# A change to a kernel

A Trainium2 kernel in raw Bass for eight cores. Each change is traced through the code before it is run; then its result is given, and at the end why.

## The inputs

From the reference program:

~~~python
D_MODEL = 2048
BATCH = 4
SEQ = 4096
DEPTH = 2
GRID_W = 64
CTX_LEN = 256
HEAD_DIM = 128
AXIS_DIM = HEAD_DIM // 2
ATT_Q_HEADS = 12
ATT_KV_HEADS = 4
ATT_GROUPS = ATT_Q_HEADS // ATT_KV_HEADS
ATT_WIDTH = ATT_Q_HEADS * HEAD_DIM
KV_WIDTH = ATT_KV_HEADS * HEAD_DIM
AUX_WIDTH = D_MODEL - ATT_WIDTH
AUX_GROUPS = 4
AUX_GROUP_DIM = AUX_WIDTH // AUX_GROUPS
CONV_WIDTH = 3
POOL_WINDOWS = (2, 4, 8, 16)
WINDOW = 128
Q_BLOCK = 128
BAND = Q_BLOCK + 2 * WINDOW
ROPE_THETA = 10000.0
FFN_HIDDEN = -(-8 * D_MODEL // (3 * 256)) * 256
N_MOD = 6
EPS = 1e-6
NEG_INF = -1e30
ATT_SCALE = HEAD_DIM ** -0.5
IN_WIDTHS_AB = (ATT_WIDTH, KV_WIDTH, KV_WIDTH, AUX_WIDTH, AUX_WIDTH, AUX_WIDTH)
IN_WIDTHS_CD = (ATT_WIDTH, KV_WIDTH, KV_WIDTH, AUX_WIDTH)
kernel_name = "hybrid_prefix_dit_block"
def setup_inputs(seed: int = 0) -> dict:
    key = jax.random.key(seed)
    keys = iter(jax.random.split(key, 64))
    f32 = jnp.float32
    def nrm(shape, scale):
        return jax.random.normal(next(keys), shape, f32) * scale
    def gain(n):
        return jnp.ones((n,), f32) + nrm((n,), 0.02)
    d_in_ab = sum(IN_WIDTHS_AB)
    d_in_cd = sum(IN_WIDTHS_CD)
    inp = {}
    inp['x'] = nrm((BATCH, SEQ, D_MODEL), 1.0)
    inp['c'] = nrm((BATCH, D_MODEL), 1.0)
    inp['ctx'] = nrm((BATCH, CTX_LEN, D_MODEL), 1.0)
    inp['c_ctx'] = nrm((D_MODEL,), 1.0)
    inp['l0_norm1_g'] = gain(D_MODEL)
    inp['l0_w_mod'] = nrm((D_MODEL, N_MOD * D_MODEL), 0.5 * D_MODEL ** -0.5)
    inp['l0_b_mod'] = nrm((N_MOD * D_MODEL,), 0.02)
    inp['l0_w_in'] = nrm((D_MODEL, d_in_ab), D_MODEL ** -0.5)
    inp['l0_q_norm_g'] = gain(HEAD_DIM)
    inp['l0_k_norm_g'] = gain(HEAD_DIM)
    inp['l0_conv_w'] = nrm((CONV_WIDTH, AUX_WIDTH), CONV_WIDTH ** -0.5)
    inp['l0_w_out'] = nrm((D_MODEL, D_MODEL), D_MODEL ** -0.5)
    inp['l0_norm2_g'] = gain(D_MODEL)
    inp['l0_w_gate'] = nrm((D_MODEL, FFN_HIDDEN), D_MODEL ** -0.5)
    inp['l0_w_up'] = nrm((D_MODEL, FFN_HIDDEN), D_MODEL ** -0.5)
    inp['l0_w_down'] = nrm((FFN_HIDDEN, D_MODEL), FFN_HIDDEN ** -0.5)
    inp['l1_norm1_g'] = gain(D_MODEL)
    inp['l1_w_mod'] = nrm((D_MODEL, N_MOD * D_MODEL), 0.5 * D_MODEL ** -0.5)
    inp['l1_b_mod'] = nrm((N_MOD * D_MODEL,), 0.02)
    inp['l1_w_in'] = nrm((D_MODEL, d_in_cd), D_MODEL ** -0.5)
    inp['l1_q_norm_g'] = gain(HEAD_DIM)
    inp['l1_k_norm_g'] = gain(HEAD_DIM)
    inp['l1_sink'] = nrm((ATT_Q_HEADS,), 0.5)
    inp['l1_pool_w'] = nrm((AUX_GROUPS, AUX_GROUP_DIM, AUX_GROUP_DIM), AUX_GROUP_DIM ** -0.5)
    inp['l1_pool_scale'] = gain(AUX_WIDTH)
    inp['l1_w_out'] = nrm((D_MODEL, D_MODEL), D_MODEL ** -0.5)
    inp['l1_norm2_g'] = gain(D_MODEL)
    inp['l1_w_gate'] = nrm((D_MODEL, FFN_HIDDEN), D_MODEL ** -0.5)
    inp['l1_w_up'] = nrm((D_MODEL, FFN_HIDDEN), D_MODEL ** -0.5)
    inp['l1_w_down'] = nrm((FFN_HIDDEN, D_MODEL), FFN_HIDDEN ** -0.5)
    inp['final_norm_g'] = gain(D_MODEL)
    return inp
~~~

## The kernel

This version passes the check below. Parts that the changes do not touch are left out, as marked.

~~~python
# ... lines 1 to 3 stand in the diff
import concourse.mybir as mybir
from concourse.bass_utils import run_bass_kernel_spmd
F32 = mybir.dt.float32
BF16 = mybir.dt.bfloat16
AF = mybir.ActivationFunctionType
ALU = mybir.AluOpType
D = 2048
KD = 16
S = 4096
LC = 256
HD = 128
NQH = 12
NKV = 4
FF = 5632
EPS = 1e-6
ATT_SCALE = HD ** -0.5
NOWN = 2176
NT = NOWN + LC
NALL = S + LC
NKT = NALL // 128
XBLK = [(0, 512), (512, 512), (1024, 512), (1536, 512), (2048, 384),
        (2432, 512), (2944, 512), (3456, 512), (3968, 384)]
XPAD = [512, 512, 512, 512, 388, 512, 512, 512, 384]
QBLK = XBLK[:5]
# ... lines 28 to 37 left out
V_CONV = _o + 16
# ... lines 39 to 41 left out
V_SEL = _o + 76
# ... lines 43 to 49 left out
class Slot:
    __slots__ = ("name", "w", "rs", "const", "lo", "hi", "over", "wt", "ws")
    def __init__(self, name):
# ... lines 53 to 56 left out
        self.lo = self.hi = None
        self.over = []
        self.wt = -1
        self.ws = None
class Sched:
    def __init__(self, nc):
        self.nc = nc
        self.q = {e: [] for e in ("pe", "act", "dve", "pool", "sp")}
        self.esem = {e: nc.alloc_semaphore("es_" + e) for e in ("pe", "act", "dve")}
        self.ecnt = {e: 0 for e in self.esem}
        self.waited = {e: {} for e in self.q}
# ... lines 68 to 72 left out
    def _wait(self, eng, tok):
# ... lines 74 to 79 left out
        if self.waited[eng].get(k, 0) >= val:
            return
        self.waited[eng][k] = val
        self.q[eng].append(("wait", sem, val))
    def _deps(self, eng, reads, writes):
        for s in reads:
            for o in s.over:
                assert o.wt <= s.wt, ("stale read", s.name, o.name)
            self._wait(eng, s.w)
            if s.ws:
                for tok in s.ws.values():
                    self._wait(eng, tok)
        for s in writes:
            if s.ws is not None:
# ... lines 94 to 98 left out
    def _mark(self, tok, reads, writes):
# ... lines 100 to 104 left out
        for s in writes:
            if s.ws is not None:
                s.ws[id(sem)] = tok
# ... lines 108 to 111 left out
    def late(self, q, out, in_, key, reads, writes, n=24):
        if not self.plan:
            self.held.append((self.nop + n, (q, out, in_, key, reads, writes)))
# ... lines 115 to 131 left out
    def op(self, eng, fn, reads=(), writes=()):
        if self.plan:
            return
        self.nop += 1
        self._flush(reads, writes)
        self._deps(eng, reads, writes)
        self.ecnt[eng] += 1
        tok = (self.esem[eng], self.ecnt[eng])
        self.q[eng].append(("op", fn, self.esem[eng]))
        self._mark(tok, reads, writes)
    def dma(self, q, out, in_, key, reads=(), writes=()):
# ... lines 143 to 146 left out
    def _dma(self, q, out, in_, key, reads=(), writes=()):
        if key not in self.dsem:
            self.dsem[key] = [self.nc.alloc_semaphore("ds_" + key), 0]
# ... lines 150 to 156 left out
    def finish(self):
        while self.held:
            self._dma(*self.held.popleft()[1])
        for o in self.esem:
            if self.ecnt[o] > 0:
                self._wait("sp", (self.esem[o], self.ecnt[o]))
        for ent in self.dsem.values():
            if ent[1]:
                self._wait("sp", (ent[0], ent[1]))
# ... lines 166 to 192 left out
class Side:
# ... lines 194 to 196 left out
    def add(self, gen):
        self.q.append(gen)
# ... lines 199 to 206 left out
    def drain(self):
        while self.step():
            pass
    def weave(self, main, rate, start=0.0):
        self.credit = -start
        for w in main:
            self.credit += rate * (1.0 if w is None else w)
# ... lines 214 to 219 left out
def build_program():
    nc = bass.Bass("TRN2", target_bir_lowering=False)
    sc = Sched(nc)
# ... lines 223 to 237 left out
    waux = din("w_aux", [4, 6, 128, 1024])
# ... lines 239 to 244 left out
    aux_d = dscr("aux", [4, 128, NT], BF16)
    u_d = dscr("ud", [128, 17, 512], BF16)
    hT_d = dscr("hT", [KD, 128, NT], F32)
    hn_d = dscr("hn", [KD, 128, NT], BF16)
    xn_d = dscr("xn1", [KD, 128, NT], BF16)
    wo_d = dscr("wo1", [4, 128, 8192], BF16)
    ARENA = 53208
    arena = nc.alloc_sbuf_tensor("arena", [128, ARENA], F32)
    slots = []
    class Region:
        def __init__(self, at):
            self.at = at
        def take(self, name, words, parts=1):
            at = self.at
            self.at += words * parts
            assert self.at <= ARENA, (name, self.at)
            ss = []
            for i in range(parts):
                s = Slot(f"{name}{i}")
                s.lo, s.hi = at + i * words, at + (i + 1) * words
                for o in slots:
                    if o.lo < s.hi and s.lo < o.hi:
                        s.over.append(o)
                        o.over.append(s)
                ss.append(s)
            slots.extend(ss)
            return arena[:, at:at + words * parts], ss
    def bf(ap):
        return ap.bitcast(BF16)
    def v3(ap, a):
        return ap.rearrange("p (a b) -> p a b", a=a)
    R = Region(0)
    cb, (s_cb,) = R.take("cb", NCB // 2)
    cb = bf(cb)
    vecs, (s_vecs,) = R.take("vecs", NV)
    dvc, (s_dvc,) = R.take("dvc", 36)
    dvm, s_dvm = R.take("dvm", 32, 12)
    scvp, (s_scvp,) = R.take("scvp", 256)
    scvp = v3(bf(scvp), 16)
    mst, (s_mst,) = R.take("mst", 512)
    one32, (s_one32,) = R.take("one32", 128)
    NRING = 3
    ringa, s_ring = R.take("ring", 4096, NRING)
    ring = [bf(ringa[:, 4096 * i:4096 * (i + 1)]) for i in range(NRING)]
    s_quad = [[[[Slot(f"quad{i}{w}{a}{b}") for b in range(2)] for a in range(2)] for w in range(2)]
              for i in range(NRING)]
    BASE = R.at
    R = Region(BASE)
    xnA, s_xnA = [], []
    for b in range(5):
        a, (s_,) = R.take(f"xnA{b}", 16 * XPAD[b] // 2)
        xnA.append(v3(bf(a), 16))
        s_xnA.append(s_)
    p1 = R.at
    XG, s_XG = R.take("XG", 1024, 9)
    XG = [XG[:, 1024 * i:1024 * (i + 1)] for i in range(9)]
    p2 = R.at
    R2 = Region(p1)
    csA, s_csA = R2.take("csA", NT, 2)
    p3 = R2.at
    zb, (s_zall,) = R2.take("zb", 2440)
    gcS, s_gcS = R2.take("gcS", 512, 2)
# ... lines 307 to 312 stand in the diff
            a, s = R.take(pre + nm, w, k)
            o[nm] = [a[:, w * i:w * (i + 1)] for i in range(k)]
            if h:
                o[nm] = [bf(x) for x in o[nm]]
            o["s_" + nm] = s
        return o
    RA = Region(p2)
    TA = tset(RA, (("ko", 2, 256, 1), ("vb", 2, 256, 1), ("rs", 1, 512, 0), ("ta", 2, 512, 0), ("sqn", 5, 256, 1),
                   ("cs1", 4, 512, 0), ("tr", 1, 512, 0), ("tk", 2, 512, 0), ("t5", 1, 512, 0), ("sqh", 2, 256, 1),
                   ("kn", 2, 256, 1)))
    TX = tset(Region(p2 + 1024), (("tr", 1, 512, 0), ("tk", 1, 512, 0), ("ko", 2, 256, 1), ("kn", 1, 256, 1)), "x")
    TQ = {k: TA[k] + TX.get(k, []) for k in TA}
    TK = dict(TA, tk=TA["tk"] + [mst], s_tk=TA["s_tk"] + [s_mst])
    SQ = [list(TA["sqn"]), list(TA["s_sqn"])]
    at_ta = p2 + 256 * 4 + 512
    for i in range(4):
        a, s = Region(at_ta + 256 * i).take(f"sqx{i}", 256)
        SQ[0].append(bf(a))
        SQ[1] += s
    assert s[0].hi == at_ta + 1024 and TA["s_ta"][0].lo == at_ta and TA["s_ta"][1].hi == at_ta + 1024
    def place(off, name, words, parts=1, half=False):
        a, s = Region(BASE + off).take(name, words, parts)
        o = [a[:, words * i:words * (i + 1)] for i in range(parts)]
        return ([bf(x) for x in o] if half else o), s
    assert p1 - BASE == 19488 and p3 - BASE == 24352 and p2 - BASE == 28704
# ... lines 338 to 341 left out
    for i, off in ((0, 29216), (1, 4352)):
        a, s_qa[i] = Region(BASE + off).take(f"qa{i}_", 256, 16)
        qa[i] = v3(bf(a), 16)
    hnst, s_hnst = place(8448, "hnst", 1024, 2, True)
    hnst = [v3(x, 4) for x in hnst]
    a, s_Xb = Region(BASE + 10496).take("Xb", 512, 16)
    Xb = v3(a, 16)
    TBs = tset(Region(BASE + 24352), (("tA", 2, 512, 0), ("rs", 1, 512, 0), ("ta", 2, 512, 0), ("sq", 2, 512, 0),
# ... lines 350 to 355 left out
    a, s_Pw = Region(BASE + 33312).take("Pw", 256, 10)
    Pw = [bf(a[:, 1280 * i:1280 * (i + 1)]) for i in range(2)]
# ... lines 358 to 371 left out
    class FSet:
        def __init__(self, pre, T, hn, X, aT, S, tmp, hb, sqf):
            self.T, H = T, T // 2
            self.H = H
            def many(nm, w, offs, half=False):
                o, ss = [], []
                for i, off in enumerate(offs):
                    (x,), (y,) = place(off, f"{pre}{nm}{i}_", w, 1, half)
# ... lines 380 to 444 left out
    banks = [pairs[i // 2][:, (i % 2) * 512:(i % 2 + 1) * 512] for i in range(8)]
    s_bank = [Slot(f"bank{i}") for i in range(8)]
    s_dram = {}
    def sd(name):
        if name not in s_dram:
            s_dram[name] = Slot("d_" + name)
            s_dram[name].ws = {}
        return s_dram[name]
    class WStream:
# ... lines 454 to 473 left out
        def take(self, src, reads=()):
            if sc.plan:
                self.items.append((src, reads))
                return 0
            u = self.used
            self.used += 1
            self.pump()
            assert u < self.loaded, "ring too short for what is held"
            return self.slot.pop(u)
        def release(self, i):
            if sc.plan:
                return
            self.free.append(i)
            self.pump()
    ws = WStream()
    def w16(u, n=512):
        return ring[u][:, 0:16 * n].rearrange("p (k n) -> p k n", k=16)
    ones = cb[:, C_ONES:C_ONES + 128]
    rotm = cb[:, C_ROT:C_ROT + 128]
    def vcol(c, n=1):
        return vecs[:, c:c + n]
# ... lines 495 to 502 left out
    def mm(e, out, lhsT, rhs, start, stop):
        return e.matmul(out, lhsT=lhsT, rhs=rhs, start=start, stop=stop)
    def mod_gen(l, p, bk=7):
        for t in range(4):
            u = ws.take(W[l]["mod"][4 * p + t])
            wt = w16(u)
            wb = banks[bk]
            def f1(e, wt=wt, wb=wb):
                for kk in range(4):
                    for g in range(4):
                        k = 4 * kk + g
                        ins = mm(e, wb[32 * g:32 * g + 32, :], scvp[:, k, :], wt[:, k, :], kk == 0, kk == 3)
# ... lines 515 to 520 left out
            def f2(e, wb=wb):
                for cc in range(4):
                    ins = mm(e, wb[:, 2 * cc:2 * cc + 2], mst[:, 128 * cc:128 * cc + 128], vcol(V_SEL, 2), True, True)
# ... lines 524 to 569 left out
        for (lo, hi, j) in segs:
# ... lines 571 to 573 left out
    def apply2(l, pb_, c, segs, ta, s_ta, dst, s_dst, eng="act"):
        for (lo, hi, j) in segs:
# ... lines 576 to 619 left out
    def head_item(u, cc, T, src, s_src, c0, n, gcol, cs, s_cs, store, first=False, last=False, wsrc=None, post=None):
# ... lines 621 to 627 left out
        ko, s_ko = ix(T, "ko", h)
        t5, s_t5 = ix(T, "t5", h)
        def proj():
            pbk.append(next_bank())
            pb = pbk[0]
            if first:
                u[0] = ws.take(wsrc)
            wt = w16(u[0])
            def f(e):
                for k in range(KD):
                    ins = mm(e, banks[pb][:, 0:n], wt[:, k, cc * 128:cc * 128 + 128], src[:, k, c0:c0 + n],
                             k == 0, k == KD - 1)
                return ins
# ... lines 641 to 643 left out
        def s1():
            pb = pbk[0]
# ... lines 646 to 656 left out
        def s2b():
            pb = pbk[0]
# ... lines 659 to 679 left out
    def tok_item(u, T, src, s_src, c0, store, first=False, last=False, wsrc=None, post=None):
        v = vcount[0]
        vcount[0] += 1
        bk = []
        vb, s_vb = ix(T, "vb", v)
        def proj():
# ... lines 686 to 688 left out
            wt = w16(u[0])
            def f(e):
                for k in range(KD):
                    ins = mm(e, banks[bk[0]][:, :], src[:, k, c0:c0 + 128], wt[:, k, :], k == 0, k == KD - 1)
                return ins
# ... lines 694 to 721 left out
    def norm0_gen(i):
# ... lines 723 to 733 left out
        if i == 0:
            for c in range(KD):
                src, ss = xc(c)
                apply1(0, 1, c, segs0(b), src, ss, TA["rs"][0], TA["s_rs"][0], src, ss)
            for t in range(4):
                yield
                for c in range(4 * t, 4 * t + 4):
                    apply2(0, 0, c, segs0(b), *xc(c), xnA[tgt][:, c, :], s_xnA[tgt])
# ... lines 742 to 745 left out
        for c in range(KD + 1):
            if c < KD:
                src, ss = xc(c)
                apply1(0, 1, c, segs0(b), src, ss, TA["rs"][0], TA["s_rs"][0], *ix(TA, "ta", c))
            if c > 0:
                apply2(0, 0, c - 1, segs0(b), *ix(TA, "ta", c - 1), xnA[tgt][:, c - 1, :], s_xnA[tgt])
# ... lines 752 to 756 left out
    def load_csA():
        for t in range(2):
            sc.dma("sp", csA[:, NT * t:NT * (t + 1)], rope[t, :, 0:NT], key=f"csA{t}", writes=[s_csA[t]])
    def stage_a0(side):
# ... lines 761 to 776 left out
        for i, b in enumerate(order0):
            a, n = XBLK[b]
            tgt = i if b > 4 else b
            def pre(i=i):
                side.drain()
# ... lines 782 to 788 left out
            for h in range(NKV):
                it = head_item(uk, h, TK, xnA[tgt], [s_xnA[tgt]], 0, n, DC_QG + 1,
                               (cs[0][:, 0:n], cs[1][:, 0:n]), s_cs,
                               (kT_d[0][h, :, a:a + n], sd(f"kT0_{h}_{b}")),
# ... lines 793 to 798 left out
            for t in range(nt):
                vi.append(tok_item(uv, TA, xnA[tgt], [s_xnA[tgt]], t * 128, vstore(0, a // 128 + t),
# ... lines 801 to 803 left out
        side.drain()
        items = []
        for t in range(3):
            u = [0]
            for hh in range(4):
                for b in range(5):
                    a, n = QBLK[b]
                    h = 4 * t + hh
                    items.append(head_item(u, hh, TQ, xnA[b], [s_xnA[b]], 0, n, DC_QG,
                                           (csA[:, a:a + n], csA[:, NT + a:NT + a + n]), s_csA,
                                           (q_d[0][h, :, a:a + n], sd(f"q0_{b}")),
                                           first=(hh == 0 and b == 0), last=(hh == 3 and b == 4),
                                           wsrc=W[0]["win"][t]))
        nq = len(items)
        conv_items(items)
        for t in range(4):
            def keep(t=t):
                u = ws.take(W[1]["wout"][t])
                sc.dma("sp", wo_d[t], ring[u], key="wo1", reads=[s_ring[u]], writes=[sd(f"wo{t}")])
                ws.release(u)
            items[(12, 32, 52, nq + 7)[t]]["pre"] = keep
        items[nq + 6]["pre"] = lambda: stage_b0(side, 0)
# ... lines 826 to 838 stand in the diff
                    u[0] = ws.take(waux[c])
                    if c == 0:
                        sc.op("dve", lambda e: e.memset(zb[:, :], 0.0), writes=[s_zall])
                wt = w16(u[0], 384)
                o = (1, 2, 0)[which - 1] * 128 if which else 0
                def g(e):
                    for k in range(KD):
                        ins = mm(e, banks[bk[0]][:, 0:n], wt[:, k, o:o + 128], xnA[b][:, k, 0:n], k == 0, k == KD - 1)
                    return ins
                sc.op("pe", g, reads=[s_ring[u[0]], s_xnA[b]], writes=[s_bank[bk[0]]])
                if last:
# ... lines 850 to 856 stand in the diff
                gi = b % 2
                def A1():
                    sc.op("act", lambda e: e.activation(out=gcS[gi][:, 0:n], in_=banks[bk[0]][:, 0:n], func=AF.Copy),
                          reads=[s_bank[bk[0]]], writes=[s_gcS[gi]])
                items.append(dict(proj=f, s1=A1))
                f2, bk2, n2 = aproj(c, 2, b, False, False)
                def A2():
                    for (lo, hi, zc) in zcols(b):
                        sc.op("dve", lambda e, lo=lo, hi=hi, zc=zc: e.tensor_tensor(
                            out=zb[:, zc:zc + hi - lo], in0=banks[bk2[0]][:, lo:hi], in1=gcS[gi][:, lo:hi], op=ALU.mult),
# ... lines 867 to 899 stand in the diff
        i = 0
        while i < len(flat):
            g = [flat[i]]
            if gs == 2 and i + 1 < len(flat) and units[flat[i + 1][0]]["N"] == units[flat[i][0]]["N"]:
                g.append(flat[i + 1])
            groups.append(g)
            i += len(g)
        NG = len(groups)
        LA = len(S) // gs - 1
        LP = 1 if gs == 2 else 2
        first_g, last_g = {}, {}
        for gi, g in enumerate(groups):
            for ui, ti in g:
                first_g.setdefault(ui, gi)
                last_g[ui] = gi
# ... lines 915 to 922 left out
        cnt = [0, 0, 0]
        def nxt(k, bufs, sl):
            b = cnt[k] % len(bufs)
            cnt[k] += 1
# ... lines 927 to 968 left out
        def qk(gi):
            for k, (ui, ti) in enumerate(groups[gi]):
                un = units[ui]
                n = un["N"]
                out = banks[sb(gi, k)][:, 0:n]
                if un.get("a"):
                    out = out.rearrange("p (a b) -> p a b", a=un["a"])
                sc.op("pe", lambda e, un=un, ti=ti, out=out: mm(e, out, un["tiles"][ti][0], un["q"], True, True),
                      reads=un["kvs"] + un["qs"], writes=[s_bank[sb(gi, k)]])
# ... lines 978 to 994 left out
        def pv(gi):
            for k, (ui, ti) in enumerate(groups[gi]):
                un = units[ui]
                n = un["N"]
                ob = O[ui % 2]
                sc.op("pe", lambda e, un=un, ti=ti, k=k, n=n, ob=ob: mm(
                    e, banks[ob][:, 0:n], un["tiles"][ti][1], P(gi, k, n), ti == 0, ti == len(un["tiles"]) - 1),
                    reads=un["kvs"] + [s_P[gi % 4]], writes=[s_bank[ob]])
# ... lines 1003 to 1011 left out
        def fin(ui):
            un = units[ui]
# ... lines 1014 to 1037 left out
        for ui, un in enumerate(units):
# ... lines 1039 to 1064 left out
    def band_gen(units, S, O, DB):
        NU, LA = len(units), len(S) - 1
        def qk(si):
            un = units[si // 5]
            bk = S[si % len(S)]
            def f(e):
                for (k, lo, hi) in un["qk"][si % 5]:
                    ins = mm(e, banks[bk][:, lo:hi], k, un["q"][:, lo:hi], True, True)
                return ins
# ... lines 1074 to 1102 left out
        def pv(h, j):
            un = units[h]
# ... lines 1105 to 1107 left out
            def f(e):
                for (v, lo, hi) in un["pv"][k]:
                    ins = e.matmul(banks[ob][:, lo:hi], lhsT=v, rhs=p[:, lo:hi], start=j == 0, stop=j == 4,
                                   skip_group_check=True)
                return ins
# ... lines 1113 to 1121 left out
        def out(h):
            un = units[h]
# ... lines 1124 to 1128 left out
        for h, un in enumerate(units):
# ... lines 1130 to 1158 left out
    def load_qa(l, p, part=None):
        b = ORD[l][p]
        a, n = QBLK[b]
        i = (p + l) % 2
        qrd = [sd(f"q0_{b}")] if l == 0 else [sd(f"q1x_{t}_{si}") for t in range(2) for si, (x, y) in enumerate(SPL0[t])
                                              if a < TB[t][0] + y and TB[t][0] + x < a + n]
        for t in range(3 if part != 1 else 0):
            sc.dma("sp", qa[i][:, 4 * t:4 * t + 4, 0:n], q_d[l][4 * t:4 * t + 4, :, a:a + n].rearrange("h p n -> p h n"),
                   key=f"qa{i}{t}", reads=qrd, writes=s_qa[i][4 * t:4 * t + 4])
        if l == 0 and part != 0:
            sc.dma("sp", qa[i][:, 12:16, 0:n], aux_d[:, :, a:a + n].rearrange("h p n -> p h n"),
                   key=f"qa{i}3", reads=[sd(f"aux_{b}")], writes=s_qa[i][12:16])
# ... lines 1171 to 1173 left out
    def load_Xb(l, p, only=None):
        b = ORD[l][p]
        a, n = QBLK[b]
        for g in range(4) if only is None else (only,):
            if l == 0:
                src = xB[b][g].rearrange("p (c n) -> p c n", c=4)[:, :, 0:n]
                rd = []
            else:
                src = hT_d[4 * g:4 * g + 4, :, a:a + n].rearrange("c p n -> p c n")
                rd = hslots(a, n, "L0")
            sc.dma("sp", Xb[:, 4 * g:4 * g + 4, 0:n], src, key=f"Xb{g}", reads=rd, writes=s_Xb[4 * g:4 * g + 4])
# ... lines 1185 to 1191 left out
    def norm2_gen(l, p, nblk, cost=0.7, eng="act"):
        b = ORD[l][p]
        for c in range(KD + 1):
            if c < KD:
                apply1(l, 4, c, oseg(b), Xb[:, c, :], s_Xb[c], TBs["rs"][0], TBs["s_rs"][0], *ix(TBs, "ta", c))
            if c > 0:
                d = c - 1
                h = (d // 4) % 2
                apply2(l, 3, d, oseg(b), *ix(TBs, "ta", d), hnst[h][:, d % 4, :], s_hnst[h], eng)
                if d % 4 == 3:
                    hn_store(l, b, d)
            if p + 1 < nblk and c > 0 and c % 4 == 0:
                load_Xb(l, p + 1, c // 4 - 1)
            yield cost
    def wout_gen(l, p, nblk, F, prev, ahead=0, last=False, mid=None):
        b = ORD[l][p]
        a, n = QBLK[b]
# ... lines 1209 to 1214 left out
        def square(d):
# ... lines 1216 to 1219 left out
            else:
                sc.op("dve", lambda e: e.tensor_tensor(out=sq[:, 0:n], in0=Xb[:, d, 0:n], in1=Xb[:, d, 0:n],
                                                       op=ALU.mult), reads=[s_Xb[d]], writes=[s_sq])
        def add(d):
            if d > 0:
                sq, s_sq = ix(TBs, "sq", d)
                sc.op("dve", lambda e: e.tensor_tensor(out=acc[:, 0:n], in0=acc[:, 0:n], in1=sq[:, 0:n], op=ALU.add),
                      reads=[s_acc, s_sq], writes=[s_acc])
        for t in range(4):
            u = ws.take(W[0]["wout"][t]) if l == 0 else ws.take(wo_d[t], [sd(f"wo{t}")])
            wt = w16(u)
            for c in range(4):
                dch = 4 * t + c
                bk = F[dch % len(F)]
                if last and t == 0 and c == 0:
                    for c_ in range(4):
                        def f0(e, wt=wt, c=c_, bk=F[c_]):
                            for k in list(range(8)) + list(range(12, 16)):
                                ins = mm(e, banks[bk][:, 0:n], wt[:, k, c * 128:c * 128 + 128], qa[i][:, k, 0:n],
                                         k == 0, False)
                            return ins
                        sc.op("pe", f0, reads=[s_ring[u]] + s_qa[i][0:8] + s_qa[i][12:16], writes=[s_bank[F[c_]]])
# ... lines 1242 to 1245 left out
                for kq in range(4) if not (last and t == 0) else ():
                    def f(e, wt=wt, c=c, kq=kq, bk=bk):
                        for k in range(4 * kq, 4 * kq + 4):
                            ins = mm(e, banks[bk][:, 0:n], wt[:, k, c * 128:c * 128 + 128], qa[i][:, k, 0:n],
                                     k == 0, k == KD - 1)
                        return ins
                    sc.op("pe", f, reads=[s_ring[u]] + s_qa[i][4 * kq:4 * kq + 4], writes=[s_bank[bk]])
                    if kq == 0:
# ... lines 1254 to 1256 left out
                    if kq == 3 and dch > 0:
                        square(dch - 1)
                    if kq == 2 and dch > 1:
                        add(dch - 2)
                    if kq < 3:
                        yield 1.0
                if last and t == 0:
                    def f1(e, wt=wt, c=c, bk=bk):
                        for k in range(8, 12):
                            ins = mm(e, banks[bk][:, 0:n], wt[:, k, c * 128:c * 128 + 128], qa[i][:, k, 0:n],
                                     False, k == 11)
                        return ins
                    sc.op("pe", f1, reads=[s_ring[u]] + s_qa[i][8:12], writes=[s_bank[bk]])
# ... lines 1270 to 1273 left out
                if c == 3:
                    ws.release(u)
                for (lo, hi, j) in oseg(b):
                    sc.op("dve", lambda e, dch=dch, lo=lo, hi=hi, j=j, bk=bk: e.scalar_tensor_tensor(
                        out=Xb[:, dch, lo:hi], in0=banks[bk][:, lo:hi], scalar=mcol(l, j, 2, dch),
                        in1=Xb[:, dch, lo:hi], op0=ALU.mult, op1=ALU.add),
                        reads=[s_bank[bk], s_mod(l, 2), s_Xb[dch]], writes=[s_Xb[dch]])
                if c == 3:
                    sc.late("sp", hT_d[4 * t:4 * t + 4, :, a:a + n].rearrange("c p n -> p c n"),
                            Xb[:, 4 * t:4 * t + 4, 0:n], f"hs{t}", s_Xb[4 * t:4 * t + 4], [sd(f"hm{l}_{b}")], 60)
                yield 1.0 if len(F) > 1 else 1.3
        if p + 2 < nblk:
            load_qa(l, p + 2)
        square(KD - 1)
        yield 1.0 if l == 0 else 3.0
        add(KD - 2)
        add(KD - 1)
        yield 1.0 if l == 0 else 3.0
        bk = F[0]
        sc.op("pe", lambda e: mm(e, banks[bk][:, 0:n], one32[:, :], acc[:, 0:n], True, True),
              reads=[s_acc, s_one32], writes=[s_bank[bk]])
        rstd(n, bk, TBs["rs"][0][:, 0:n], TBs["s_rs"][0])
        yield 1.5
    def wout_last(side, l, p, nblk, prev):
# ... lines 1298 to 1304 stand in the diff
        side.add(norm2_gen(l, p, nblk, 2.0))
    def stage_b0(side, step=1):
        kvl = [(p, g) for p in range(5) for g in range(NKV)]
        def kv_load(k):
            if k >= len(kvl):
                return
            b, g = kvl[k]
            i = k % 2
            sc.dma("sp", kvb[i][:, 0:NALL], kT_d[0][g], key=f"kv{i}k",
                   reads=[sd(f"kT0_{g}_{x}") for x in range(9)], writes=[s_kvb[i]])
            sc.dma("sp", kvb[i][:, NALL:2 * NALL], v_d[0][g].rearrange("p t d -> p (t d)"), key=f"kv{i}v",
                   reads=[sd(f"v0_{t}") for t in range(NKT)] + [s_kvb[i]], writes=[s_kvb[i]])
        if step == 0:
            kv_load(0)
# ... lines 1319 to 1326 stand in the diff
            q, s_q = qa[p % 2], s_qa[p % 2]
            new = []
            for g in range(NKV):
                k = NKV * p + g
                kv = kvb[k % 2]
# ... lines 1332 to 1341 stand in the diff
                                        out=q[:, h, 0:n], outs=[s_q[h]], hook=hook if h == 3 * g else None))
                else:
                    sl = s_q[3 * g:3 * g + 3]
                    new.append(dict(q=q[:, 3 * g:3 * g + 3, 0:128], qs=sl, N=384, a=3, tiles=tiles, kvs=kvs,
                                    out=q[:, 3 * g:3 * g + 3, 0:128], outs=sl, hook=hook))
                    for h in range(3 * g, 3 * g + 3):
# ... lines 1348 to 1366 stand in the diff
                sc.dma("sp", dst[:, :, 0:256], kT_d[1][:, :, NOWN:NT].rearrange("g p n -> p g n"), key="kc1",
                       reads=[sd("kT1_1")], writes=[s_])
            else:
                sc.dma("sp", dst[:, :, :].rearrange("p g (t d) -> p g t d", t=2),
                       v_d[1][:, :, 17:19, :].rearrange("g p t d -> p g t d"), key="vc1",
                       reads=[sd("v1_17"), sd("v1_18")], writes=[s_])
        load_ub(0)
        kw_load(0)
        load_qa(1, 0)
    def win(b):
        j0 = 4 * b
        return j0, max(j0 - 1, 0), min(j0 + 4, 16)
    def load_ub(b):
        if b < 4:
            j0, lo, hi = win(b)
            sc.dma("sp", ub[:, 0:hi - lo + 1, :], u_d[:, lo:hi + 1, :], key="ub",
                   reads=[sd(f"u_{t}") for t in range(lo, hi + 1)], writes=[s_ub])
    def kw_load(b):
        if b < 4:
# ... lines 1386 to 1388 left out
            sc.dma("sp", kw[i][:, :, 0:128 * nb], kT_d[1][:, :, 128 * lo:128 * (hi + 1)].rearrange("g p n -> p g n"),
                   key=f"kw{i}", reads=[sd("kT1_0")] + ([sd("kT1_1")] if b > 1 else []), writes=[s_kw[i]])
            sc.dma("sp", vw[i][:, :, 0:128 * nb].rearrange("p g (t d) -> p g t d", d=128),
                   v_d[1][:, :, lo:hi + 1, :].rearrange("g p t d -> p g t d"), key=f"vw{i}",
                   reads=[sd(f"v1_{t}") for t in range(lo, hi + 1)], writes=[s_vw[i]])
    def stage_b1(side):
        def pool_gen(b, F=(6, 7)):
            j0, lo, hi = win(b)
            i = (b + 1) % 2
            for g in range(4):
                b0, b1 = F[g % 2], F[(g + 1) % 2]
                def f(e, g=g, b0=b0):
                    for qt in range(4):
                        jt = j0 + qt
                        rels = [r for r in (-1, 0, 1) if lo <= jt + r <= hi]
                        for ii, r in enumerate(rels):
                            wh = 3 if (jt == 0 and r == 0) else (r + 1)
                            bm = cb[:, C_BM + (g * 4 + wh) * 128:C_BM + (g * 4 + wh + 1) * 128]
                            ins = mm(e, banks[b0][:, qt * 128:(qt + 1) * 128],
                                     ub[:, jt + r - lo, g * 128:(g + 1) * 128], bm, ii == 0, ii == len(rels) - 1)
                    return ins
                sc.op("pe", f, reads=[s_ub, s_cb], writes=[s_bank[b0]])
                pi = g % 2
                sc.op("act", lambda e, pi=pi, b0=b0: e.activation(out=pls[pi][:, :], in_=banks[b0][:, :], func=AF.Copy),
                      reads=[s_bank[b0]], writes=[s_pls[pi]])
                yield
                sc.op("pe", lambda e, g=g, pi=pi, b1=b1: mm(e, banks[b1][:, :], cb[:, C_PW + g * 128:C_PW + (g + 1) * 128],
                                                     pls[pi][:, :], True, True),
                      reads=[s_pls[pi], s_cb], writes=[s_bank[b1]])
                sc.op("dve", lambda e, g=g, b1=b1: e.tensor_scalar(out=qa[i][:, 12 + g, :], in0=banks[b1][:, :],
                                                            scalar1=vcol(V_PSC + g), scalar2=None, op0=ALU.mult),
                      reads=[s_bank[b1], s_vecs], writes=[s_qa[i][12 + g]])
                yield 1.5
            load_ub(b + 1)
        load_Xb(1, 0)
        load_qa(1, 1)
        steps = [iter(())]
# ... lines 1426 to 1432 left out
        for b in range(4):
# ... lines 1434 to 1436 left out
            for h in range(NQH):
# ... lines 1438 to 1449 left out
                def begin(b=b):
                    side.drain()
                    if b > 1:
                        steps[0] = norm2_gen(1, b - 2, 4)
                    side.add(beside(pool_gen(b), steps[0], 7))
                def start(b=b):
                    kw_load(b + 1)
                    if b > 0:
                        side.add(wout_gen(1, b - 1, 4, (6, 7), steps[0]))
                units.append(dict(q=q[:, h, :], s_q=s_qa[1 - i][h], lo=0 if j0 else 128, qk=parts(kt, kc1),
                                  pv=parts(vt, vc1), kvs=[s_kc1, s_vc1, s_kw[i], s_vw[i]], sink=dcol(DC_SINKE + h),
                                  rate=(0.2, 1.4, 1.55, 1.55)[b], hooks=[(-3, begin), (6, start)] if h == 0 else []))
        side.weave(band_gen(units, (0, 1, 2), (3, 4), 5), 1.0)
        side.drain()
        wout_last(side, 1, 3, 4, norm2_gen(1, 2, 4))
# ... lines 1465 to 1496 left out
    def ffn_gen(l, tb, loads, after=None):
# ... lines 1498 to 1500 left out
        H, N = fs.H, fs.N
        hn, s_hn, X, s_X, S, s_S, tmp, s_tmp = fs.hn, fs.s_hn, fs.X, fs.s_X, fs.S, fs.s_S, fs.tmp, fs.s_tmp
# ... lines 1503 to 1535 left out
        def unit(u, wh, ui, f0, sums):
# ... lines 1537 to 1556 left out
            pb = [banks[i][:, 0:N] for i in (a, b, c)]
# ... lines 1558 to 1560 left out
            def prod(A, sA, B, sB, out, s_out, start):
                def f(e):
                    for k in range(8):
                        ins = e.matmul(out, lhsT=A[:, k, :], rhs=B[k], start=start and k == 0, stop=k == 7,
                                       skip_group_check=True)
                    return ins
                sc.op("pe", f, reads=[sA] + sB, writes=[s_out])
# ... lines 1568 to 1623 left out
                        def f():
                            if len(us_) < jj + 2:
                                us_.append(ws.take(W[l]["wgu"][half * 11 + jj + 1]))
                            ssum(us_[jj + 1], 0, m)
# ... lines 1628 to 1658 left out
        for half in range(2):
# ... lines 1660 to 1671 left out
            def add():
                if pend:
                    o, so, a, b = pend.pop(0)
                    sc.op("dve", lambda e: e.tensor_tensor(out=accf[:, a:b], in0=accf[:, a:b], in1=o, op=ALU.add),
                          reads=[s_accf, so], writes=[s_accf])
            for t in range(8):
                u = ws.take(W[l]["wd"][half * 8 + t])
                wt = ring[u][:, 0:5632].rearrange("p (f n) -> p f n", f=22)
                for c2 in range(2):
# ... lines 1681 to 1683 left out
                    for si, (a, b) in enumerate(spl):
                        bk = q[0] % 4
                        q[0] += 1
                        def f(e, a=a, b=b, bk=bk, c2=c2, wt=wt):
                            for f_ in range(22):
                                ins = mm(e, banks[bk][:, 0:b - a], wt[:, f_, c2 * 128:c2 * 128 + 128], aT[f_][:, a:b],
                                         f_ == 0, f_ == 21)
                            return ins
# ... lines 1692 to 1739 left out
        for si, (a, b) in enumerate(spl):
# ... lines 1741 to 1747 left out
            for t in range(8):
                u = ws.take(W[l]["wd"][8 + t])
                wt = ring[u][:, 0:5632].rearrange("p (f n) -> p f n", f=22)
                for c2 in range(2):
# ... lines 1752 to 1756 left out
                    def f(e, a=a, b=b, bk=bk, c2=c2, wt=wt):
                        for f_ in range(22):
                            ins = mm(e, banks[bk][:, 0:b - a], wt[:, f_, c2 * 128:c2 * 128 + 128], aT[f_][:, a:b],
                                     f_ == 0, f_ == 21)
                        return ins
# ... lines 1762 to 1797 left out
    def norm1_gen(tb):
# ... lines 1799 to 1802 left out
        for g in range(KD // w):
            for si, (a, b) in enumerate(SPL0[tb]):
                n = b - a
                segs = [(0, n, 0)]
                if tb == 1 and b > NOWN - c0:
                    m = max(NOWN - c0 - a, 0)
                    segs = ([(0, m, 0)] if m else []) + [(m, n, 1)]
# ... lines 1810 to 1812 left out
        cnt = [0]
        def compute(p, X, s_X):
            g, a, b, segs = p[3:]
# ... lines 1816 to 1849 left out
    def load_xn1(g):
        T = TB[0][1]
        sc.dma("sp", xn1[0][g], xn_d[2 * g:2 * g + 2, :, 0:T].rearrange("c p n -> p c n"),
               key=f"xn1{g}", reads=[sd(f"xn1_{g}")], writes=[s_xn1[0][g]])
    def a1_items(side, tb):
# ... lines 1855 to 1876 left out
        for which in range(2):
# ... lines 1878 to 1897 left out
        items[0]["pre"] = pre if tb == 0 else (lambda: (side.drain(), pre()))
# ... lines 1899 to 1901 left out
    def body():
        hcount[0] = vcount[0] = bcount[0] = 0
        side = Side()
# ... lines 1905 to 1910 left out
        side.drain()
# ... lines 1912 to 1915 left out
        side.drain()
# ... lines 1917 to 1920 left out
        side.drain()
        side.add(paced(final_gen(), 6.0))
        side.weave(ffn_gen(1, 1, {}), 1.0)
        side.drain()
    sc.plan = True
    body()
    sc.plan = False
# ... lines 1928 to 1998 left out
def _tiles(w, kp, n):
    w = np.asarray(w, np.float32)
    K, N = w.shape
# ... lines 2002 to 2021 left out
def kernel(**inp):
# ... lines 2023 to 2032 left out
    for core in range(8):
# ... lines 2034 to 2061 left out
        cw = np.asarray(inp["l0_conv_w"], f32)
        if mirror:
            cw = cw[::-1]
# ... lines 2065 to 2069 left out
        cv = np.zeros((128, 16, 2), f32)
# ... lines 2071 to 2084 left out
    for core in range(8):
# ... lines 2086 to 2092 left out
~~~

## The check

Each version is built for the chip and then run in the instruction-level simulator with its race detector on. The run must end, and the outputs must be finite and agree with the reference within bounds. A version can fail by a data race, a semaphore race, a deadlock, NaN or inf, wrong values, a read of memory that it has not written, or a refusal by the build. The simulator fills memory that was never written with NaN and refuses most reads of bytes that still belong to an earlier tile.

## Change 1, to the kernel above

~~~diff
--- before.py
+++ after.py
@@ -1,3 +1,4 @@
+import itertools
 import numpy as np
 from collections import deque
 import concourse.bass as bass
@@ -307,6 +308,12 @@
     gcS = [gcS[:, 512 * i:512 * i + 512] for i in range(2)]
     cvt, (s_cvt,) = R2.take("cvt", 512)
     assert R2.at <= p2
+    sv, (s_sv,) = Region(BASE + 28336).take("sv", 20)
+    (zb2, (s_zb2,)), (cvt2, (s_cvt2,)) = (Region(BASE + o).take(nm, w) for o, nm, w in
+                                          ((25376, "zb2", 1420), (27820, "cvt2", 512)))
+    gcB, s_gcB = Region(BASE + 26796).take("gcB", 512, 2)
+    koB, s_koB = Region(BASE + 28448).take("koB", 256, 2)
+    koB = [bf(koB[:, 256 * i:256 * (i + 1)]) for i in range(2)]
     def tset(R, spec, pre=""):
         o = {}
         for nm, k, w, h in spec:
@@ -826,13 +833,12 @@
         for _ in pipe(items):
             pass
     def conv_items(items):
-        zseg = {4: [(0, 128, 2049), (128, 384, 2179), (384, 385, 2177)]}
         cnt = [0, 0]
         u = [0]
         def aproj(c, which, b, first, last):
             bk = []
             cnt[0] += 1
-            n = QBLK[b][1] + (1 if b == 4 and which else 0)
+            n = 512
             def f():
                 bk.append(next_bank())
                 if first:
@@ -850,7 +856,7 @@
                     ws.release(u[0])
             return f, bk, n
         def zcols(b):
-            return zseg.get(b, [(0, 512, 1 + 512 * b)])
+            return [(0, 512, 1 + 512 * b)]
         for c in range(4):
             def gcu(b, c=c):
                 f, bk, n = aproj(c, 1, b, b == 0, False)
@@ -867,33 +873,95 @@
                             reads=[s_bank[bk2[0]], s_gcS[gi]], writes=[s_zall])
                 items.append(dict(proj=f2, s1=A2))
             def gb(b, c=c):
-                f, bk, n = aproj(c, 0, b, False, b == 4)
+                f, bk, n = aproj(c, 0, b, False, b == 1)
                 p = cnt[1]
                 cnt[1] += 1
                 a = QBLK[b][0]
                 def A():
-                    cw = V_CONV + 3 * c
-                    for (lo, hi, zc) in zcols(b)[:2]:
-                        m = hi - lo
-                        o = cvt[:, lo:hi]
-                        sc.op("dve", lambda e, o=o, zc=zc, m=m: e.tensor_scalar(
-                            out=o, in0=zb[:, zc:zc + m], scalar1=vcol(cw + 1), scalar2=None, op0=ALU.mult),
-                            reads=[s_zall, s_vecs], writes=[s_cvt])
-                        for d, w in ((-1, 0), (1, 2)):
-                            sc.op("dve", lambda e, o=o, zc=zc, m=m, d=d, w=w: e.scalar_tensor_tensor(
-                                out=o, in0=zb[:, zc + d:zc + d + m], scalar=vcol(cw + w), in1=o,
-                                op0=ALU.mult, op1=ALU.add), reads=[s_zall, s_vecs, s_cvt], writes=[s_cvt])
+                    m = 512 - 2 * b
+                    taps(zb, s_zall, 1 + 512 * b, m, c, cvt, s_cvt)
                     ko, sko = ix(TA, "ko", p)
-                    sc.op("dve", lambda e: e.tensor_tensor(out=ko[:, 0:n], in0=banks[bk[0]][:, 0:n], in1=cvt[:, 0:n],
+                    sc.op("dve", lambda e: e.tensor_tensor(out=ko[:, 0:m], in0=banks[bk[0]][:, 0:m], in1=cvt[:, 0:m],
                                                            op=ALU.mult),
                           reads=[s_bank[bk[0]], s_cvt], writes=[sko])
-                    sc.late("sp", aux_d[c, :, a:a + n], ko[:, 0:n], f"{sko.name}", [sko], [sd(f"aux_{b}")])
+                    if b == 1:
+                        sc.op("act", lambda e: e.activation(out=sv[:, 5 * c:5 * c + 2], in_=banks[bk[0]][:, 510:512],
+                                                            func=AF.Copy), reads=[s_bank[bk[0]]], writes=[s_sv, s_bank[bk[0]]])
+                        sc.op("act", lambda e: e.activation(out=sv[:, 5 * c + 2:5 * c + 5], in_=zb[:, 1022:1025],
+                                                            func=AF.Copy), reads=[s_zall], writes=[s_sv])
+                    sc.late("sp", aux_d[c, :, a:a + m], ko[:, 0:m], f"{sko.name}", [sko], [sd(f"aux_{b}")])
                 items.append(dict(proj=f, s1=A))
             gcu(0)
-            for b in range(1, 5):
-                gcu(b)
-                gb(b - 1)
-            gb(4)
+            gcu(1)
+            gb(0)
+            gb(1)
+    def taps(z, s_z, zc, m, c, cv, s_cv, lo=0):
+        cw = V_CONV + 3 * c
+        o = cv[:, lo:lo + m]
+        sc.op("dve", lambda e: e.tensor_scalar(out=o, in0=z[:, zc:zc + m], scalar1=vcol(cw + 1), scalar2=None,
+                                               op0=ALU.mult), reads=[s_z, s_vecs], writes=[s_cv])
+        for d, w in ((-1, 0), (1, 2)):
+            sc.op("dve", lambda e, d=d, w=w: e.scalar_tensor_tensor(
+                out=o, in0=z[:, zc + d:zc + d + m], scalar=vcol(cw + w), in1=o, op0=ALU.mult, op1=ALU.add),
+                reads=[s_z, s_vecs, s_cv], writes=[s_cv])
+    def conv_gen(bk):
+        segs = {2: [(0, 512, 3)], 3: [(0, 512, 515)], 4: [(0, 128, 1027), (128, 384, 1157), (384, 385, 1155)]}
+        cnt = [0]
+        sc.op("dve", lambda e: e.memset(zb2[:, :], 0.0), writes=[s_zb2])
+        pb = banks[bk]
+        for c in range(4):
+            u = ws.take(waux[c])
+            wt = w16(u, 384)
+            def prod(which, b, n):
+                for kq in range(4):
+                    def f(e, kq=kq, wt=wt):
+                        for k in range(4 * kq, 4 * kq + 4):
+                            ins = mm(e, pb[:, 0:n], wt[:, k, 128 * which:128 * which + 128], xnA[b][:, k, 0:n],
+                                     k == 0, k == KD - 1)
+                        return ins
+                    sc.op("pe", f, reads=[s_ring[u], s_xnA[b]], writes=[s_bank[bk]])
+                    if kq < 3:
+                        yield 1.0
+            def conv(b):
+                n, a = QBLK[b][1], QBLK[b][0]
+                for lo, hi, zc in segs[b][:2]:
+                    taps(zb2, s_zb2, zc, hi - lo, c, cvt2, s_cvt2, lo)
+                ko, sko = koB[cnt[0] % 2], s_koB[cnt[0] % 2]
+                cnt[0] += 1
+                sc.op("dve", lambda e: e.tensor_tensor(out=ko[:, 0:n], in0=pb[:, 0:n], in1=cvt2[:, 0:n], op=ALU.mult),
+                      reads=[s_bank[bk], s_cvt2], writes=[sko])
+                sc.late("sp", aux_d[c, :, a:a + n], ko[:, 0:n], f"{sko.name}", [sko], [sd(f"aux_{b}")])
+            sc.op("act", lambda e, c=c: e.activation(out=zb2[:, 0:3], in_=sv[:, 5 * c + 2:5 * c + 5], func=AF.Copy),
+                  reads=[s_sv], writes=[s_zb2])
+            for b in (2, 3, 4):
+                n = QBLK[b][1] + (b == 4)
+                yield from prod(1, b, n)
+                g, s_g = gcB[:, 512 * (b % 2):512 * (b % 2) + n], s_gcB[b % 2]
+                sc.op("act", lambda e, g=g, n=n: e.activation(out=g, in_=pb[:, 0:n], func=AF.Copy),
+                      reads=[s_bank[bk]], writes=[s_g])
+                yield 1.3
+                yield from prod(2, b, n)
+                for lo, hi, zc in segs[b]:
+                    sc.op("dve", lambda e, lo=lo, hi=hi, zc=zc, g=g: e.tensor_tensor(
+                        out=zb2[:, zc:zc + hi - lo], in0=pb[:, lo:hi], in1=g[:, lo:hi], op=ALU.mult),
+                        reads=[s_bank[bk], s_g], writes=[s_zb2])
+                yield 1.3
+                if b == 2:
+                    taps(zb2, s_zb2, 1, 2, c, cvt2, s_cvt2)
+                    ko, sko = koB[cnt[0] % 2], s_koB[cnt[0] % 2]
+                    cnt[0] += 1
+                    sc.op("dve", lambda e, ko=ko, c=c: e.tensor_tensor(
+                        out=ko[:, 0:2], in0=sv[:, 5 * c:5 * c + 2], in1=cvt2[:, 0:2], op=ALU.mult),
+                        reads=[s_sv, s_cvt2], writes=[sko])
+                    sc.late("sp", aux_d[c, :, 1022:1024], ko[:, 0:2], f"{sko.name}", [sko], [sd("aux_1")])
+                else:
+                    yield from prod(0, b - 1, 512)
+                    conv(b - 1)
+                    yield 1.3
+            yield from prod(0, 4, 384)
+            ws.release(u)
+            conv(4)
+            yield 1.3
     def attn_gen(units, gs, S, O, DB):
         flat = [(ui, ti) for ui, un in enumerate(units) for ti in range(len(un["tiles"]))]
         groups = []
@@ -1298,7 +1366,7 @@
         xs = xsum_gen(l, 0)
         for k, _ in enumerate(wout_gen(l, p, nblk, (0, 1, 2, 3), prev, 0, True,
                                        lambda: load_hn(l, 0, (0, 4, 1, 5, 2, 6, 3, 7)))):
-            if k >= 28:
+            if k >= 24:
                 next(xs, None)
         for _ in xs:
             pass
@@ -1319,8 +1387,8 @@
             load_qa(0, 0, 0)
             return
         load_qa(0, 0, 1)
-        load_qa(0, 1)
-        steps = [iter(())]
+        load_qa(0, 1, 0)
+        steps, tail = [iter(())], [None]
         units = []
         for p, b in enumerate(ORD[0]):
             n = QBLK[b][1]
@@ -1332,10 +1400,7 @@
                 tiles = [(kv[:, 128 * t:128 * t + 128], kv[:, NALL + 128 * t:NALL + 128 * t + 128], None)
                          for t in range(NKT)]
                 kvs = [s_kvb[k % 2]]
-                def hook(k=k):
-                    kv_load(k + 1)
-                    if k == 1:
-                        load_Xb(0, 0)
+                hook = lambda k=k: kv_load(k + 1)
                 if b < 4:
                     for h in range(3 * g, 3 * g + 3):
                         new.append(dict(q=q[:, h, 0:n], qs=[s_q[h]], N=n, tiles=tiles, kvs=kvs,
@@ -1348,19 +1413,23 @@
                         new.append(dict(q=q[:, h, 128:384], qs=[s_q[h]], N=256, tiles=tiles[17:19],
                                         kvs=kvs, out=q[:, h, 128:384], outs=[s_q[h]]))
             for un in new:
-                un["rate"] = (0.105, 0.345, 0.4, 0.97, 0.4)[p]
+                un["rate"] = (0.78, 0.345, 0.4, 0.97, 0.4)[p]
             def start(p=p):
                 steps[0] = norm2_gen(0, p - 2, 5, 0.7, "dve") if p > 1 else iter(())
                 side.add(wout_gen(0, p - 1, 5, (7,), steps[0], 5))
+                if p == 4:
+                    tail[0] = norm2_gen(0, 3, 5, 0.7, "dve")
+                    side.add(itertools.islice(tail[0], 9))
             if p > 0:
-                new[0]["before"] = side.drain
+                new[0]["before"] = side.drain if p > 1 else lambda: (side.drain(), load_Xb(0, 0), load_qa(0, 1, 1))
                 new[0]["start"] = start
             units += new
+        side.add(conv_gen(7))
         for p in (2, 3, 4):
             side.add(mod_gen(0, p))
         side.weave(attn_gen(units, 2, (0, 1, 2, 3), (4, 5), 6), 1.0, 1.0)
         side.drain()
-        wout_last(side, 0, 4, 5, norm2_gen(0, 3, 5))
+        wout_last(side, 0, 4, 5, tail[0])
     def b1_loads():
         for t, (dst, s_) in enumerate(((kc1, s_kc1), (vc1, s_vc1))):
             if t == 0:
~~~

### Trace

**Step 1. Hunks in order.**
- `import itertools`.
- New slots `sv`, `zb2`, `cvt2`, `gcB`, `koB` in the arena.
- `conv_items`: blocks 2 to 4 drop out, `n = 512`, and an extra save goes into `sv`.
- New `taps`, and new `conv_gen(bk)` on bank 7 with its own four takes of `waux[c]`.
- `wout_last`: `k >= 28` becomes `k >= 24`.
- `stage_b0`: `load_qa(0, 1, 0)` replaces `load_qa(0, 1)`. `load_Xb(0, 0)` and the aux part of qa[1] move to the drain before p=1. The p=0 rate is 0.78. Nine steps of `norm2_gen(0, 3)` run under p=4, and `tail[0]` goes to `wout_last`.

**Step 2. Addresses, in words from BASE.**
- Old: csA 19488..24352, zb ..26792, gcS ..27816, cvt ..28328, p2 = 28704, TA ko 28704..29216.
- New: zb2 25376..26796, gcB ..27820, cvt2 ..28332, sv 28336..28356, koB 28448..28960.
- The new slots are mutually disjoint.
- sv misses zb, gcS and cvt, so filling it while those are live harms nothing.
- koB1 shares words with TA ko0. All the new slots go through `take`, which records `over` in both directions.

**Step 3. Does something written during p=0 land on them?** TBs starts at 24352: tA ..25376, rs ..25888, ta ..26912, sq ..27936. `rs`, `ta` and `sq` are used by `wout_gen` and `norm2_gen`, both started only for p>0, after the drain. zb2 begins exactly where tA ends. The remaining TBs entries and the body of `fin` are left out. If attention wrote one of them above 25376, the `stale read` assertion could fire. No printed line shows such a write.

**Step 4. Is xnA[2..4] intact while conv_gen runs?**
- xnA2 is 8192..12288, xnA3 ..16384, xnA4 ..19488.
- qa[1] is 4352..8448, and its part 15 (8192..8448) lies on xnA2. `load_qa(0, 1, 0)` fills parts 0..11, ending at 7424, so it touches xnA1 only, which conv_gen never reads.
- Xb is 10496..18688, on xnA2 to xnA4. Its load now follows `side.drain()` in p=1's `before`, as does `load_qa(0, 1, 1)`.
- The place of kvb is left out. kvb[0] was already loaded at item nq+6 while xnA0..4 were still needed, so it lies outside them. kvb[1] is loaded at the first hook, and its address is not visible. The gap 0..4352 below qa[1] is exactly its size (2·4352 bf16). This stays an open risk, not a finding.

**Step 5. conv_items by hand.**
- For c=0, `gcu(0)` fills zb 1..512, `gcu(1)` fills 513..1024, then `gb(0)` runs `taps` at zc=1, m=512, reading 0..513. Column 0 comes from the memset.
- `gb(1)`: m=510, zc=513, reads 512..1023, all written. It stores aux 512..1021.
- The take is at b=0 and the release at `b == 1`, which is the last item of each c. That is six items per c, 24 in all.
- With nq = 60, the indices nq+6 = 66 and nq+7 = 67 exist among 84. At 66 `waux[1]` is taken and at 67 `keep` takes another. Two of the three ring slots are held.

**Step 6. The save into sv.** ACT reads bank columns 510:512 after DVE read the same bank. The Trainium skill's PSUM page says even two reads of one bank and quadrant by different engines collide. Here ACT lists `s_bank[bk[0]]` under `writes`, after the DVE op lists it under `reads`, so ACT waits for DVE, and the next PE write waits for ACT. The second copy takes zb[1022:1025], positions 1021 to 1023, and lists `s_zall`. Next c's `gcu` writes zb, and must wait for that reader.

**Step 7. conv_gen indices.**
- zb2[0:3] gets positions 1021..1023. Block 2 lands at 3..514, block 3 at 515..1026, and block 4 at 1027..1154, its halo at 1155, ctx at 1157..1412.
- Each is the old column minus 1022 (2049→1027, 2177→1155, 2179→1157). Columns 1156 and 1413 stay zero from the memset, and 1413 < 1420.
- First trip b=2: `taps(zb2, s_zb2, 1, 2, …)` reads 0..3 after block 2 is written, multiplies by sv[5c:5c+2] and stores aux 1022:1024. This is exactly the hole left in Step 5.
- Middle, b=3: `prod(0, 2, 512)` and `conv(2)` read 2..515, and 515 was just written.
- Last: `conv(3)` reads up to 1027, written at b=4. `conv(4)` uses `segs[4][:2]`, covering cvt2 0..383.
- Weight offsets: the old `(1, 2, 0)[which - 1] * 128` gives 128 and 256, equal to `128 * which`. The halo n=385 applies to which 1 and 2, and xnA4 has 388 columns.

**Step 8. Closures run later: is any loop variable lost?** `f` binds `kq` and `wt`; `which`, `b`, `n` are arguments of `prod`. The ops bind `g`, `n`, `c`, `ko`, `lo`, `hi`, `zc`. In `conv` and `taps` the names are locals of one call, and `d`, `w` are defaults. `sc.late` receives ready APs. Nothing is late-bound wrongly.

**Step 9. Bank 7 and the ring.** Attention uses banks 0 to 3, 4, 5 and 6. conv_gen and mod_gen share bank 7 but stand one after the other in the side queue. Each PE group, ACT copy and DVE read names `s_bank[bk]`. Each c holds one ring slot and releases it. The plan pass runs the same generators, so the order of takes agrees.

**Step 10. Aux stores and loads.** `load_qa(0, 0, 1)` needs aux_0 if ORD[0] starts with block 0 (left out, though N=384 sits with b=4 and rates go by p). aux_1 has three sources: ko0, ko1 and koB keys. They are separate semaphores kept in `ws` by `id(sem)`, and every one is waited. Its load follows the drain. Blocks 2 to 4 load still later. A koB rewrite calls `_flush(reads, writes)`, and the write then waits for the DMA's read.

**Step 11. Operand rules.** `tensor_tensor` of sv and cvt2 has two SBUF inputs, both starting at partition 0, so the different-quadrant hang described in the Trainium skill's Vector engine page does not arise. The other `tensor_tensor` multiplies have one PSUM input. ACT writes fp32 SBUF.

**Step 12. The tail.** At p=4 the side queue holds wout_gen(0,3) and then nine steps, c=0..8, of `norm2_gen(0, 3)`. rs of p=3 is ready by then. Each `load_Xb(0, 4, g)`, at c=4 and c=8, follows `apply1` on those chunks. `wout_last` continues at c=9, so Xb groups only arrive earlier. rs is rewritten only at the end of wout_gen(0,4). Where `mid` is called and how `prev` is advanced are left out, so `k >= 24` against the hn loads cannot be fully closed. A too-early sum would show as the stale assertion in the build. `islice` is an ordinary iterator, though `Side.step` is unseen.

**Step 13. Weighing.** No fault follows from the printed lines. The seam arithmetic agrees at positions 1022 to 1024 and at the halo. The riskiest new access is conv_gen reading xnA[2..4] during attention. It is closed by `load_qa(0, 1, 0)` together with `side.drain(), load_Xb(0, 0), load_qa(0, 1, 1)`. What remains is unseen overlap (TBs' later entries, kvb[1]) and the earlier xsum, and these would most likely end as a refused build. The forecast is a pass.

Verdict before the run: it passes the check (chance of passing: 83 in 100).

### Result

The version passed the check. It also gave the right result on a Trainium2 chip.

## Why change 1 passed

A near version failed with a data race:

~~~text
RaceCondition: Single-core race (core 0)
READ(arena) without proper synchronization with prior op WRITE(arena) that updates ds_ring0 to 160, but this READ only waited on ds_ring0 >= 144. The prior op is SDMA packets on SWDGE queue 0 (qPoolDynamic) engines 0,1,2,3,4,5,6,7,8,9,10,11,12,13,14,15 (#25 on engine 0).
Prior Instruction I-65623 :  PL DMACopy out=[dt.bfloat16@arena_set+6508:[[106416, 128], [1024, 6], [1, 1024]]] in=[dt.float32@w_aux_set+2359296:[[1024, 128], [131072, 6], [1, 1024]]] queue=qPoolDynamic mode=Copy oob_is_err=True cce_op=AluOpType.bypass single_packet=False ant_dge_precooked=False  update:S[ds_ring0]+=16
[cut]
~~~

From that version to this one:

~~~diff
--- before.py
+++ after.py
@@ -915,5 +915,5 @@
             def prod(which, b, n):
                 for kq in range(4):
-                    def f(e, kq=kq):
+                    def f(e, kq=kq, wt=wt):
                         for k in range(4 * kq, 4 * kq + 4):
                             ins = mm(e, pb[:, 0:n], wt[:, k, 128 * which:128 * which + 128], xnA[b][:, k, 0:n],
~~~

The place that could most easily have broken is a name captured in `conv_gen`. `sc.op` calls nothing at once: it stores `("op", fn, self.esem[eng])`, while `_deps` fixes the waits immediately from `s_ring[u]`. `wt = w16(u, 384)` is rebound for each `c`, and `prod` reads it from the enclosing generator. The default in `def f(e, kq=kq, wt=wt):` freezes the ring view that belongs to the slot waited on.

The near version lacks only `wt=wt`. Its functions, called later, all use the last `wt`, that of c=3, while the waits still follow each c's own slot. The message fits: the write's source offset 2359296 is 3·6·131072, so it is `waux[3]`, loaded into ring slot 0. It raises `ds_ring0` to 160, the tenth load, and the READ waited only for 144, the ninth. The reader is cut from the message; likely it is a `prod` matmul of c below 3. The near version's values, and its run on a chip, are not run.

The deciding rule comes from the code: a wait protects the slot named in `reads`, not the address a deferred function resolves later.

The trace in hindsight. Step 8 decided it: "`f` binds `kq` and `wt`" names the very binding whose loss makes the near version race.

Step 10 is false in "aux_1 has three sources: ko0, ko1 and koB keys". `gb` runs b=0, 1 for each c, so `gb(1)` always has an odd p and, if the left-out `ix` takes it modulo the list, uses ko1. Four koB uses per c put the two-column piece in koB0 each time. That makes two sources, and the waits still hold.

Steps 3, 4 and 12 rested on left-out lines (TBs' later entries, kvb[1], `mid`, `prev`). The pass settles these for the checked build, and the right chip result agrees.

To carry over. When matmuls move into a generator that rebinds a weight view per pass, check that each deferred function binds that view at creation, so that the bytes it reads belong to the slot listed in its `reads`.
